# A change to a kernel

A Trainium2 kernel in raw Bass. Each change is traced through the code before it is run; then its result is given, and at the end why.

## The inputs

From the reference program:

~~~python
D_MODEL = 1024
BATCH = 1
SEQ = 256
DEPTH = 2
D_MIX = D_MODEL
HEAD_DIM = 64
RET_HEADS = 4
RET_WIDTH = RET_HEADS * HEAD_DIM
RET_CHUNK = 128
ROPE_BASE = 10000.0
NSA_HEADS = 8
NSA_KV_HEADS = 2
NSA_GROUP = NSA_HEADS // NSA_KV_HEADS
NSA_WIDTH = NSA_HEADS * HEAD_DIM
NSA_KV_WIDTH = NSA_KV_HEADS * HEAD_DIM
CMP_LEN = 32
CMP_STRIDE = 16
SEL_LEN = 64
N_SELECT = 16
WINDOW = 512
NSA_QBLOCK = 64
N_BRANCH = 3
FORCE_SCORE = 1.0e4
LRU_WIDTH = D_MIX - RET_WIDTH - NSA_WIDTH
LRU_BLOCKS = 4
LRU_BLOCK_DIM = LRU_WIDTH // LRU_BLOCKS
CONV_WIDTH = 4
LRU_C = 8.0
DEEPNORM_ALPHA = (2.0 * DEPTH) ** 0.25
DEEPNORM_BETA = (8.0 * DEPTH) ** -0.25
LN_EPS = 1e-5
IN_SIZES = (RET_WIDTH,) * 4 + (NSA_WIDTH,) + (NSA_KV_WIDTH,) * 6 + (NSA_WIDTH, NSA_HEADS * N_BRANCH, LRU_WIDTH, LRU_WIDTH)
D_IN = sum(IN_SIZES)
IN_SPLIT_POINTS = tuple(int(v) for v in np.cumsum(IN_SIZES)[:-1])
DEPTH_2 = 1
GRID_W = 64
CTX_LEN = 256
EPS = 1e-6
MLSTM_HEADS = 4
MLSTM_DH = 128
MLSTM_CHUNK = 128
def setup_inputs(seed=0):
    out = dict(first_inputs(seed))
    for name, value in second_inputs(seed + 1).items():
        if name != "x":
            out[name + "_2"] = value
    return out
def setup_inputs(seed=0):
    import zlib
    import numpy as np
    out = dict(_drawn_inputs(seed))
    spreads = {}
    factors = {'lru_b_a': 8.0,
     'lru_b_x': 8.0,
     'norm_mix_g_2': 3.138,
     'mlstm_norm_g_2': 16.994,
     'attn_q_norm_g_2': 8.0,
     'attn_k_norm_g_2': 8.0,
     'attn_sink_2': 8.0,
     'norm_ffn_g_2': 4.5}
    for name, (base, spread) in spreads.items():
        noise = np.random.default_rng([zlib.crc32(name.encode()), seed]).standard_normal(out[name].shape)
        drawn = base * np.exp(spread * noise) if base else spread * noise
        out[name] = __import__('jax').numpy.asarray(drawn.astype(out[name].dtype))
    for name, factor in factors.items():
        out[name] = (out[name] * factor).astype(out[name].dtype)
    return out
~~~

## The kernel

This version passes the check below. Parts that the changes do not touch are left out, as marked.

~~~python
import concourse.bass as bass
from concourse import mybir
from contextlib import ExitStack
import numpy as np
F32 = mybir.dt.float32
I32 = mybir.dt.int32
U32 = mybir.dt.uint32
ALU = mybir.AluOpType
ACT = mybir.ActivationFunctionType
AX = mybir.AxisListType
P = 128
D = 1024
KC = D // P
S = 256
TT = S // P
DEPTH = 2
HD = 64
EPS_LN = 1e-5
EPS_RMS = 1e-6
ALPHA = (2.0 * DEPTH) ** 0.25
NEG = -1e30
# ... lines 22 to 27 stand in the diff
K_SCALE = MD ** -0.5
SLOT = KC * 512
NW = 3
# ... lines 31 to 44 left out
C_ID = 0
# ... lines 46 to 54 left out
C_ANY = C_CMASK + TT * CMP_N
# ... lines 56 to 60 left out
V_LRU = 0
V_POS = V_LRU + DEPTH * 16
V_WG = V_POS + DEPTH * 2 * CMP_L
V_MG = V_WG + DEPTH * 2 * 2 * HD
# ... lines 65 to 67 left out
V_END = V_GFFN + KC
def constants():
# ... lines 70 to 83 left out
    half = HD // 2
# ... lines 85 to 89 left out
    ang_b = np.concatenate([(pos // 64).astype(np.float32)[:, None] * inv_b,
                            (pos % 64).astype(np.float32)[:, None] * inv_b], 1)
    for ang, cc, cs in ((ang_a, C_COSA, C_SINA), (ang_b, C_COSB, C_SINB)):
        cos, sin = np.cos(ang), np.sin(ang)
        for t in range(TT):
            r = slice(t * P, (t + 1) * P)
            c[:, cc + t * HD:cc + (t + 1) * HD] = np.concatenate([cos[r], cos[r]], 1)
            c[:, cs + t * HD:cs + (t + 1) * HD] = np.concatenate([-sin[r], sin[r]], 1)
    full = np.full((P, P), NEG)
# ... lines 99 to 101 left out
    for (d, t), m in masks.items():
        at = C_MM + (d * TT + t) * 512
        c[:, at:at + 512] = np.concatenate(m, 1)
    ends = np.arange(CMP_N) * CMP_S + CMP_L - 1
    for t in range(TT):
        tok = t * P + i
        ok = ends[None, :] <= tok[:, None]
        c[:, C_CMASK + t * CMP_N:C_CMASK + (t + 1) * CMP_N] = np.where(ok, 0.0, NEG)
# ... lines 110 to 114 left out
def view(ap, offset, dims):
    return bass.AP(ap.tensor, ap.offset + offset, [list(ap.ap[0])] + [list(d) for d in dims])
def every(ap, n, axis=1):
    dims = [list(d) for d in ap.ap]
    dims.insert(axis, [0, n])
    return bass.AP(ap.tensor, ap.offset, dims)
def program(nc, a, out):
# ... lines 122 to 131 left out
    with ctx:
        const = sb("const", C_END)
        par = sb("par", V_END)
# ... lines 135 to 145 left out
        def take(n, at=None):
            if at is None:
                at = used["a"]
                used["a"] += n
                assert used["a"] <= ARENA, used
            return arena[:, at:at + n]
        chunks = []
        for layer in range(DEPTH):
            mods = [("ada", 0, n) for n in ((0, 1), (3, 4))[layer]]
            chunks += [("w1", layer, 1), ("w1", layer, 0), ("w1", layer, 2), mods[0], ("w1", layer, 3), mods[1]]
            chunks += [("w1", layer, 4), ("cmp", layer, 0), ("w1", layer, 5), ("w1", layer, 6)]
# ... lines 157 to 173 left out
        bank_full = [sem(f"bank_full{b}") for b in range(NBANK + NACC)]
        bank_free = [sem(f"bank_free{b}") for b in range(NBANK + NACC)]
        ident = const[:, C_ID:C_ID + P]
# ... lines 177 to 183 stand in the diff
        retT = take(4 * S).rearrange("p (b s) -> p b s", b=4)
        ret_v = take(TT * S).rearrange("p (t c) -> p t c", t=TT)
        ret_g = take(TT * S).rearrange("p (t c) -> p t c", t=TT)
# ... lines 187 to 195 left out
        kT = take(2 * S).rearrange("p (b s) -> p b s", b=2)
        nsa_v = take(TT * 256).rearrange("p (t c) -> p t c", t=TT)
        nsa_gt = take(TT * 24).rearrange("p (t c) -> p t c", t=TT)
# ... lines 199 to 209 stand in the diff
        z = take(TT * D).rearrange("p (t d) -> p t d", t=TT)
        hc_x = z
        tmp_a = take(512)
# ... lines 213 to 331 left out
        for row, piece in plan:
# ... lines 333 to 346 left out
        sums = take_small(TT * 24).rearrange("p (t h b) -> p t h b", t=TT, h=8)
        gates3 = take_small(TT * 24).rearrange("p (t h b) -> p t h b", t=TT, h=8)
        coef = take_small(4).rearrange("p (g b) -> p g b", g=2)
        coef_c = take_small(8)
        cmax = take_small(8)
        sp4 = take_small(DEPTH * 2)
        hbias = take_small(DEPTH * 4)
# ... lines 354 to 390 left out
        def full(eng, name):
            j = jobs[name]
            eng.wait_ge(bank_full[j.bank], j.nth + 1)
            return psum[j.bank]
        def free(ins, name):
            ins.then_inc(bank_free[jobs[name].bank], 1)
        def taken(eng, name):
            j = jobs[name]
            eng.wait_ge(bank_free[j.bank], j.nth + 1)
        FIRST = ((1, 1), (2, 2), (4, 4), (8, 6), (8, 8))
        w_full = [sem(f"w_full{s}") for s in range(NW + 3)]
        def arrival(chunk):
# ... lines 403 to 408 stand in the diff
                return KC * GATED
            return SLOT
        def slot(chunk):
            s = place[chunk][0]
# ... lines 413 to 418 left out
            return wring[:, s * SLOT:s * SLOT + width(chunk)]
# ... lines 420 to 428 left out
        def _(pe):
            def job(name, kind="rot"):
                n = count[kind]
                count[kind] += 1
                bank, nth = (n % NBANK, n // NBANK) if kind == "rot" else (NBANK + n % NACC, n // NACC)
                jobs[name] = Done(bank, nth)
                if nth:
                    pe.wait_ge(bank_free[bank], nth)
                return psum[bank]
            def finish(ins, name):
                ins.then_inc(bank_full[jobs[name].bank], 1)
            def weights(chunk):
                s = place[chunk][0]
                pe.wait_ge(w_full[s], 16 * arrival(chunk))
                return slot(chunk)
            def w_used(chunk, name):
                chunk_last[chunk] = name
            def project(name, lhs, w, cols):
                bank = job(name)
# ... lines 448 to 450 left out
                finish(ins, name)
# ... lines 452 to 456 left out
            def context(n):
                if n < 4:
                    w = weights(("w2c", 0, 0)).rearrange("p (k c) -> p k c", k=KC)
                    bank = job(("mkc", n))
                    finish(project_t(bank, 0, w, n * P, hT[:, :, 0:S], S), ("mkc", n))
                    if n == 3:
                        w_used(("w2c", 0, 0), ("mkc", n))
                elif n < 8:
                    tt, half = divmod(n - 4, 2)
                    w = weights(("w2c", 0, 1)).rearrange("p (k c) -> p k c", k=KC)
                    project(("mvc", n), [hT[:, k, tt * P:(tt + 1) * P] for k in range(KC)], w[:, :, half * S:(half + 1) * S], S)
                    if n == 7:
                        w_used(("w2c", 0, 1), ("mvc", n))
            def values_and_gates(tt):
                w = weights(("w2", 0, 2)).rearrange("p (k c) -> p k c", k=KC)
                project(("akv", tt), [hT[:, k, tt * P:(tt + 1) * P] for k in range(KC)], w, GATED)
            def transposes(name, blocks):
                bank = job(name)
                for j, blk in enumerate(blocks):
                    rows_in = blk.ap[0][1]
                    cols = blk.ap[-1][1]
                    ins = pe.transpose(bank[0:cols, j * P:j * P + rows_in], blk, ident[0:rows_in, 0:rows_in])
                finish(ins, name)
# ... lines 480 to 482 left out
            for layer in range(DEPTH):
# ... lines 484 to 489 left out
                def query_rows(t):
                    w = weights(("w1", L, 1)).rearrange("p (k c) -> p k c", k=KC)
                    bank = job(("rqk", L, t))
# ... lines 493 to 496 left out
                    finish(ins, ("rqk", L, t))
                def first_query_rows():
                    w = slot(("w1", 0, 1)).rearrange("p (k c) -> p k c", k=KC)
                    two = [job(("rqk", 0, t)) for t in range(TT)]
                    for k in range(KC):
# ... lines 502 to 506 left out
                        for t in range(TT):
                            ins = pe.matmul(two[t][:, :], xT[:, k, t * P:(t + 1) * P], w[:, k, :], start=(k == 0), stop=(k == KC - 1))
                            if k == KC - 1:
                                finish(ins, ("rqk", 0, t))
                def lru_columns(t):
                    w = weights(("w1", L, 0)).rearrange("p (k c) -> p k c", k=KC)
                    bank = job(("lxg", L, t))
                    for b in range(4):
                        ins = project_t(bank, b * P, w, b * P, xT[:, :, t * P:(t + 1) * P], P)
                    finish(ins, ("lxg", L, t))
# ... lines 517 to 526 left out
                w_used(("w1", L, 1), ("rqk", L, 1))
                w_used(("w1", L, 0), ("lxg", L, 1))
                w = weights(("w1", L, 2)).rearrange("p (k c) -> p k c", k=KC)
                for j in range(2):
                    bank = job(("q", L, j))
                    for b in range(2):
                        ins = project_t(bank, b * S, w, (2 * j + b) * P, xT, S)
                    finish(ins, ("q", L, j))
                w_used(("w1", L, 2), ("q", L, 1))
                w = weights(("w1", L, 3)).rearrange("p (k c) -> p k c", k=KC)
                for j, name in enumerate(("kcvc", "kskw")):
                    bank = job((name, L))
                    for b in range(2):
                        ins = project_t(bank, b * S, w, (2 * j + b) * P, xT, S)
                    finish(ins, (name, L))
                w_used(("w1", L, 3), ("kskw", L))
# ... lines 543 to 545 left out
                for n, name in enumerate(("lr", "li")):
                    bank = job((name, L))
                    for b in range(2):
                        for s in range(2):
                            r = slice(s * HD, (s + 1) * HD)
                            at = V_WG + ((L * 2 + n) * 2 + b) * HD
                            ins = pe.matmul(bank[r, b * S:(b + 1) * S], par[r, at:at + HD], conv[r, b, :],
                                            start=True, stop=True)
                    finish(ins, (name, L))
                w = weights(("w1", L, 4)).rearrange("p (k c) -> p k c", k=KC)
# ... lines 556 to 579 stand in the diff
                    pe.wait_ge(sem("rot"), TT * L + t + 1)
                    transposes(("rT", L, t), [rot[:, t, j * P:(j + 1) * P] for j in range(4)])
                taken(pe, ("kc", L))
                for j in range(2):
                    taken(pe, ("q", L, j))
                for t in range(TT):
                    two = [job(("nc", L, t, g)) for g in range(2)]
                    for h in range(4):
                        for g in range(2):
                            r = slice(g * HD, (g + 1) * HD)
                            ins = pe.matmul(two[g][:, h * CMP_N:(h + 1) * CMP_N], qT[r, h, t * P:(t + 1) * P],
                                            kcT[r, :], start=True, stop=True)
                            if h == 3:
                                finish(ins, ("nc", L, t, g))
                for t in range(TT):
                    taken(pe, ("rT", L, t))
                for j, (s, t) in enumerate(((0, 0), (0, 1), (1, 1))):
                    two = [job(("rs", L, j, odd)) for odd in range(2)]
                    for n in range(2):
                        for odd in range(2):
                            r = slice(odd * HD, (odd + 1) * HD)
                            ins = pe.matmul(two[odd][:, n * P:(n + 1) * P], retT[r, 2 + n, s * P:(s + 1) * P],
                                            retT[r, n, t * P:(t + 1) * P], start=True, stop=True)
                            if n == 1:
                                finish(ins, ("rs", L, j, odd))
                project(("rvg", L, 1), [xT[:, k, P:2 * P] for k in range(KC)], w, 512)
                w_used(("w1", L, 5), ("rvg", L, 1))
                for j in range(3):
                    for odd in range(2):
                        taken(pe, ("rs", L, j, odd))
                for t in range(TT):
                    taken(pe, ("rvg", L, t))
                    bank = job(("ro", L, t))
# ... lines 613 to 618 left out
                    finish(ins, ("ro", L, t))
                taken(pe, ("kskw", L))
                def nsa_scores(p):
                    t, r = rounds[p]
                    nk = (t + 1) * P
                    for g in range(2):
                        half = slice(g * HD, (g + 1) * HD)
                        bank = job(("ns", L, 2 * p + g))
                        finish(pe.matmul(bank[:, 0:2 * nk].rearrange("p (b k) -> p b k", b=2),
# ... lines 628 to 635 left out
                def nsa_values(p):
                    t, r = rounds[p]
                    if r == 0:
                        job(("no", L, t), "acc")
                    bank = psum[jobs[("no", L, t)].bank]
                    for g in range(2):
                        taken(pe, ("nT", L, 2 * p + g))
                    last = 2 * (t + 1)
                    for n in range(last + 1):
# ... lines 645 to 651 stand in the diff
                                weight = of_pair(probsT, p, g)[:, (n - 1) * P:n * P]
                            ins = pe.matmul(bank[half, r * P:(r + 1) * P], v, weight, start=(n == 0), stop=(n == last))
                    if r == 3:
                        finish(ins, ("no", L, t))
                def gate_columns_t(piece):
                    w = weights(("w1", L, 6)).rearrange("p (k c) -> p k c", k=KC)
                    bank = job(("ng", L, piece))
                    finish(project_t(bank, 0, w, piece * P, xT, S), ("ng", L, piece))
                    if piece == 3:
                        w_used(("w1", L, 6), ("ng", L, 3))
# ... lines 662 to 664 left out
                def first_rows(q):
# ... lines 666 to 669 left out
                    w = weights(("wo", L, q // 2)).rearrange("p (k c) -> p k c", k=KC)
                    project(("wq", L, q), [yT[:, k, 0:P] for k in range(KC)], w[:, :, (q % 2) * S:(q % 2 + 1) * S], S)
                nsa_scores(0)
# ... lines 673 to 690 stand in the diff
                        nsa_scores(p + 2)
                    if p:
                        nsa_values(p - 1)
                    if p in gate_after[L]:
                        gate_columns_t(gate_after[L].index(p) + 1)
                    if L == DEPTH - 1 and p >= 2:
# ... lines 697 to 711 left out
                for half in range(2):
                    w = weights(("wo", L, half)).rearrange("p (k c) -> p k c", k=KC)
                    project(("wo", L, half), [yT[:, k, P:2 * P] for k in range(KC)], w, 512)
                    w_used(("wo", L, half), ("wo", L, half))
            hlT = hT[:, :, S:2 * S]
            for t in range(TT):
# ... lines 718 to 722 left out
                for c, name in ((4, "aq"), (5, "mog")):
                    w = weights(("w2", 0, c)).rearrange("p (k c) -> p k c", k=KC)
                    project((name, t), [hlT[:, k, t * P:(t + 1) * P] for k in range(KC)], w, 512)
            for c, name in ((4, "aq"), (5, "mog")):
                w_used(("w2", 0, c), (name, 1))
            values_and_gates(2)
            values_and_gates(3)
            w = weights(("w2", 0, 0)).rearrange("p (k c) -> p k c", k=KC)
            for j in range(2):
                bank = job(("mkl", j))
                for b in range(2):
                    ins = project_t(bank, b * S, w, (2 * j + b) * P, hlT, S)
                finish(ins, ("mkl", j))
            w_used(("w2", 0, 0), ("mkl", 1))
            for tt in range(4):
                taken(pe, ("akv", tt))
            for n, name in enumerate(("gi", "gf")):
                bank = job((name,))
                for tt in range(4):
                    ins = pe.transpose(bank[0:8, tt * P:(tt + 1) * P], gate_tok[:, tt, n * 8:(n + 1) * 8], ident)
                finish(ins, (name,))
            def latent_values(tt):
                w = weights(("w2", 0, 1)).rearrange("p (k c) -> p k c", k=KC)
                project(("mv", tt), [hT[:, k, tt * P:(tt + 1) * P] for k in range(KC)], w, 512)
            def mlstm_queries(j):
                w = weights(("w2", 0, 3)).rearrange("p (k c) -> p k c", k=KC)
                bank = job(("mq", j))
                for b in range(2):
                    ins = project_t(bank, b * S, w, (2 * j + b) * P, hlT, S)
                finish(ins, ("mq", j))
# ... lines 753 to 755 left out
            def attn_scores(p):
                t, r = rounds[p]
                for g in range(2):
                    half = slice(g * HD, (g + 1) * HD)
                    bank = job(("as", 2 * p + g))
                    finish(pe.matmul(bank[:, :], aqT[half, r, t * P:(t + 1) * P], akT[half, :], start=True, stop=True),
# ... lines 762 to 981 left out
        def _(sp):
# ... lines 983 to 989 left out
            for chunk in loads:
# ... lines 991 to 993 left out
                elif chunk == ("w2", 0, 2):
                    sp.wait_ge(sem("y_lru"), DEPTH)
# ... lines 996 to 1022 left out
                if chunk == ("w1", 0, 0):
                    sp.dma_start(par[:, :], a["par"]).then_inc(sem("in_const"), 16)
# ... lines 1025 to 1053 left out
                if chunk == ("w2", 0, 3):
                    sp.wait_ge(sem("x_next"), TT * DEPTH)
                    sp.dma_start(norm_g, a["norm_g"].to_broadcast([P, 512])).then_inc(sem("in_norm_g"), 16)
            for t in range(TT):
                for half in range(2):
                    c = slice(half * 512, (half + 1) * 512)
# ... lines 1060 to 1063 left out
        def _(act):
            def link(ins, name, counts={}):
                counts[name] = counts.get(name, 0) + 1
                ins.then_inc(sem(name), 1)
                act.wait_ge(sem(name), counts[name])
            def copy(dst, src, scale=1.0):
                return act.activation(dst, src, ACT.Copy, scale=scale)
            def values_and_gates(tt):
                bank = full(act, ("akv", tt))
                copy(akv[:, tt, :], bank[:, 0:256])
                free(copy(gate_tok[:, tt, :], bank[:, 256:GATED]), ("akv", tt))
# ... lines 1075 to 1083 left out
            def context(n):
                if n < 4:
                    bank = full(act, ("mkc", n))
                    free(copy(mkT[:, n, 0:S], bank[:, 0:S], K_SCALE), ("mkc", n))
                elif n < 8:
                    tt, half = divmod(n - 4, 2)
                    bank = full(act, ("mvc", n))
                    free(copy(mv[:, tt, half * S:(half + 1) * S], bank[:, 0:S]), ("mvc", n))
# ... lines 1092 to 1096 left out
            for L in range(DEPTH):
                for t, half in ((0, 0), (0, 1), (1, 0)) if L else ():
                    bank = full(act, ("xT", L, t, half))
                    free(copy(xT[:, 4 * half:4 * half + 4, t * P:(t + 1) * P], bank[:, :].rearrange("p (j s) -> p j s", j=4)),
# ... lines 1101 to 1108 left out
                for t in range(TT):
                    bank = full(act, ("lxg", L, t))
                    copy(lru_x[:, :, 3 + t * P:3 + (t + 1) * P], bank[:, 0:2 * P].rearrange("p (b s) -> p b s", b=2))
                    act.activation(tanh_buf[:, 0, t * 2 * P:(t + 1) * 2 * P], bank[:, 2 * P:4 * P], ACT.Tanh,
                                   scale=0.5).then_inc(sem("lg_tanh"), 1)
                for j in range(2):
                    bank = full(act, ("q", L, j))
                    free(copy(qT[:, 2 * j:2 * j + 2, :], bank[:, :].rearrange("p (b s) -> p b s", b=2), HD ** -0.5), ("q", L, j))
                bank = full(act, ("kskw", L))
                free(copy(kT, bank[:, :].rearrange("p (b s) -> p b s", b=2)), ("kskw", L))
# ... lines 1119 to 1124 left out
                for t in range(TT):
                    bank = full(act, ("vg", L, t))
                    copy(nsa_v[:, t, :], bank[:, 0:256])
                    free(act.activation(nsa_gt[:, t, :], bank[:, 256:280], ACT.Tanh, scale=0.5), ("vg", L, t))
                if L == DEPTH - 1:
                    act.wait_ge(sem("in_ctx"), 16)
                    for t in range(TT):
                        act.activation(hc_x[:, t, :], hc_x[:, t, :], ACT.Square,
# ... lines 1133 to 1142 stand in the diff
                def value_gate(t):
                    bank = full(act, ("rvg", L, t))
                    copy(ret_v[:, t, :], bank[:, 0:S])
# ... lines 1146 to 1149 left out
                for t in range(TT):
                    bank = full(act, ("rT", L, t))
                    free(copy(retT[:, :, t * P:(t + 1) * P], bank[:, :].rearrange("p (j s) -> p j s", j=4)), ("rT", L, t))
                for t in range(TT):
                    act.wait_ge(sem("cmp_sub"), TT * L + t + 1)
                    act.activation(cmp_s[:, t, :, :], cmp_s[:, t, :, :], ACT.Exp).then_inc(sem("cmp_probs"), 1)
# ... lines 1156 to 1178 left out
                def context_columns(half):
                    act.wait_ge(sem("ctx_scaled"), 1)
                    for k in range(4 * half, 4 * half + 4):
                        ins = act.activation(hT[:, k, 0:S], hT[:, k, 0:S], ACT.Identity, scale=modT[:, 1, k, 1:2],
# ... lines 1183 to 1192 stand in the diff
                    for g in range(2 if L == 0 else 1):
                        bank = full(act, ("nT", L, 2 * p + g))
                        free(copy(of_pair(probsT, p, g), bank[:, 0:n]), ("nT", L, 2 * p + g))
                    if p + 2 < len(rounds):
                        exps(p + 2)
                    if L == DEPTH - 1 and p < 2:
# ... lines 1199 to 1201 left out
                    if L == DEPTH - 1 and p >= 2:
                        if p == 2:
                            act.wait_ge(sem("y_lru"), DEPTH)
# ... lines 1205 to 1207 left out
                    if p in (4, 7):
                        t = rounds[p][1] // 3
                        bank = full(act, ("yT", L, t))
                        free(copy(yT[:, 0:2, t * P:(t + 1) * P],
                                  bank[:, 0:2 * P].rearrange("p (j s) -> p j s", j=2)), ("yT", L, t))
            for t in range(TT):
                act.wait_ge(sem("x_next"), TT * (DEPTH - 1) + t + 1)
# ... lines 1215 to 1226 left out
            for j in range(2):
                bank = full(act, ("mkl", j))
                free(copy(mkT[:, 2 * j:2 * j + 2, S:2 * S], bank[:, :].rearrange("p (b s) -> p b s", b=2), K_SCALE), ("mkl", j))
            for n, name in enumerate(("gi", "gf")):
                bank = full(act, (name,))
                free(act.activation(rows[n], bank[0:8, :], ACT.Identity, bias=par[0:8, V_MG + n:V_MG + n + 1]), (name,))
# ... lines 1233 to 1235 left out
            def latent_values(tt):
                bank = full(act, ("mv", tt))
                free(copy(mv[:, tt, :], bank[:, :]), ("mv", tt))
# ... lines 1239 to 1249 left out
            def mlstm_queries(j):
                bank = full(act, ("mq", j))
                free(copy(mqT[:, 2 * j:2 * j + 2, :], bank[:, :].rearrange("p (b s) -> p b s", b=2)), ("mq", j))
            def query_columns(t):
                bank = full(act, ("aqT", t))
                free(copy(aqT[:, :, t * P:(t + 1) * P], bank[:, :].rearrange("p (j s) -> p j s", j=4)), ("aqT", t))
            def attn_columns(p):
                bank = full(act, ("aT_", 2 * p))
                free(copy(softT[:, p % 2, 0:512], bank[:, :]), ("aT_", 2 * p))
            latent_values(2)
            bank = full(act, ("akT",))
            free(copy(akT, bank[:, :]), ("akT",))
# ... lines 1262 to 1328 left out
            def head_queries(h):
                bank = full(act, ("pq0", h))
                free(copy(pqT[:, 2 * h:2 * h + 2, 0:P], bank[:, 0:2 * P].rearrange("p (b s) -> p b s", b=2)), ("pq0", h))
            def head_scores(h):
                bank = full(act, ("ps0", h))
                free(copy(score[:, 0, 2 * h:2 * h + 2, :], bank[:, 0:2 * P].rearrange("p (b n) -> p b n", b=2)), ("ps0", h))
# ... lines 1335 to 1344 left out
            for g, size in enumerate(sizes):
                two = slice((g % 2) * GROUP, (g % 2) * GROUP + size)
# ... lines 1347 to 1353 left out
                for r in range(size):
# ... lines 1355 to 1357 left out
                    act.activation(diag[:, (at + r) % NDIAG, :], ident, ACT.Copy, scale=wcur[:, w:w + 1]).then_inc(sem("diag_ready"), 1)
# ... lines 1359 to 1378 left out
        def _(dve):
            counts = {}
            def link(ins, name="dve_step"):
                counts[name] = counts.get(name, 0) + 1
                ins.then_inc(sem(name), 1)
                dve.wait_ge(sem(name), counts[name])
            def tt(o, p, q, op):
                return dve.tensor_tensor(o, p, q, op)
# ... lines 1387 to 1398 left out
            def log1p_half(e, s, s2, yv):
# ... lines 1400 to 1402 left out
                link(tt(s2, s, s, ALU.mult))
                link(ts(yv, s2, ATANH[-1], ALU.mult))
                for c in reversed(ATANH[:-1]):
# ... lines 1406 to 1411 stand in the diff
                lam = lru_par[:, :, 14:16]
                def lb(v):
                    return v.rearrange("p (l b) -> p l b", l=DEPTH)
                link(ts(lb(lam_a), lam, -1.0, ALU.mult))
                link(tt(lb(lam_b), lb(lam_a), lam, ALU.max), "lam_abs")
                link(ts(hbias.rearrange("p (l b) -> p l b", l=DEPTH), lru_par[:, :, 10:14], 0.5, ALU.mult))
# ... lines 1418 to 1437 left out
            def add_bias(m0, m1):
                bias = par[:, V_ADA + m0 * KC:V_ADA + m1 * KC]
                v = modT[:, m0:m1, :, :].rearrange("p m k j -> p (m k) j")
                if m0 < 2:
                    link(stt(v, v, 0.5, every(bias, 2, 2), ALU.mult, ALU.add), "ada_bias")
                else:
                    link(stt(v[:, :, 0], v[:, :, 0], 0.5, bias, ALU.mult, ALU.add), "ada_bias")
            def gain(m, at, name):
                n = 2 if m < 2 else 1
                link(stt(modT[:, m, :, 0:n], modT[:, m, :, 0:n], 1.0, every(par[:, at:at + KC], n, 2), ALU.add, ALU.mult), name)
# ... lines 1448 to 1456 left out
            def rope(dst, src, n, cos, sin, name):
# ... lines 1458 to 1460 left out
                tt(v1, src, every(cos, n), ALU.mult)
                swapped = src.rearrange("p n (a d) -> p n a d", a=2)[:, :, ::-1, :]
                ins = tt(v2, swapped, every(sin.rearrange("p (a d) -> p a d", a=2), n), ALU.mult)
# ... lines 1464 to 1475 left out
            for L in range(DEPTH):
# ... lines 1477 to 1491 left out
                for w in range(4):
                    for b in range(2):
                        tap = par[:, pc + b * 4 + w:pc + b * 4 + w + 1]
                        src = lru_x[:, b, w:w + S]
                        if w == 0:
                            ins = ts(conv[:, b, :], src, tap, ALU.mult, par[:, pc + 8 + b:pc + 9 + b], ALU.add)
# ... lines 1498 to 1505 left out
                if L == 0:
                    dve.wait_ge(sem("cond_tanh"), 2)
                    for j in range(2):
# ... lines 1509 to 1517 stand in the diff
                    gain(1, V_GMIX, "mix_gain")
                modulation(4 if L else 1)
                if L == DEPTH - 1:
# ... lines 1521 to 1533 left out
                for t in range(TT):
                    taken(dve, ("vg", L, t))
                    link(ts(gates3[:, t, :, :].rearrange("p h b -> p (h b)"), nsa_gt[:, t, :], 1.0, ALU.add))
                    link(ts(gates3[:, t, :, 0], gates3[:, t, :, 0], const[:, C_ANY + t:C_ANY + t + 1], ALU.mult))
                def value_gate(t):
                    dve.wait_ge(sem("rg_tanh"), TT * L + t + 1)
                    bank = full(dve, ("rvg", L, t))
                    free(stt(ret_g[:, t, :], tanh_buf[:, 1 - t, 0:S], 1.0, bank[:, S:2 * S], ALU.add, ALU.mult), ("rvg", L, t))
                value_gate(0)
                for t in range(TT):
# ... lines 1544 to 1550 stand in the diff
                    link(tt(cmp_s[:, t, :, :], cmp_s[:, t, :, :], every(cmax, CMP_N, 2), ALU.subtract), "cmp_sub")
                for j in range(3):
                    at = C_DECAY + (4 * P if j == 1 else 0)
                    for odd in range(2):
                        bank = full(dve, ("rs", L, j, odd))
                        free(tt(ret_s[:, j, :].rearrange("p (n o s) -> p n o s", n=2, o=2)[:, :, odd, :],
                                bank[:, 0:2 * P].rearrange("p (n s) -> p n s", n=2),
                                const[:, at:at + 4 * P].rearrange("p (n o s) -> p n o s", n=2, o=2)[:, :, odd, :],
                                ALU.mult), ("rs", L, j, odd))
                value_gate(1)
                for t in range(TT):
# ... lines 1562 to 1568 stand in the diff
                    free(dve.tensor_copy(y[:, t, :], bank[:, 0:S]), ("ro", L, t))
                def lru_scan():
                    dve.wait_ge(sem("lru_sq"), L + 1)
# ... lines 1572 to 1576 left out
                def centre(t):
# ... lines 1578 to 1583 left out
                    link(tt(centred, heads, every(stat[:, 0:4], HD, 2), ALU.add))
# ... lines 1585 to 1588 left out
                def normalise(t):
# ... lines 1590 to 1592 left out
                    link(tt(squares, centred, every(rstd[:, 0:4], HD, 2), ALU.mult))
# ... lines 1594 to 1604 left out
                def nsa_max(p):
                    t, r = rounds[p]
                    nk = (t + 1) * P
                    for g in range(2):
# ... lines 1609 to 1611 left out
                        link(tt(b3[:, :, t * P:nk], b3[:, :, t * P:nk], every(const[:, C_TRIL:C_TRIL + P], 2), ALU.add))
                        link(dve.tensor_reduce(neg_max[:, i % 6, :], b3, AX.X, ALU.max, negate=True), "nsa_max")
                def nsa_scale(p):
# ... lines 1615 to 1618 left out
                    link(tt(coef, coef, gates3[:, t, r:8:4, 1:3], ALU.mult))
                    nk = (t + 1) * P
                    both = probs[:, p % 2, 0:4 * nk].rearrange("p (n k) -> p n k", n=4)
                    link(tt(both, both, every(coef.rearrange("p g b -> p (g b)"), nk, 2), ALU.mult), "nsa_scaled")
# ... lines 1623 to 1632 left out
                def first_rows(q):
# ... lines 1634 to 1636 left out
                    c = slice(q * S, (q + 1) * S)
# ... lines 1638 to 1641 left out
                if L == DEPTH - 1:
                    dve.wait_ge(sem("in_ctxT"), 16)
                    dve.wait_ge(sem("ctx_root"), 16)
                    link(tt(hT[:, :, 0:S], hT[:, :, 0:S], every(ctx_root, KC), ALU.mult), "ctx_scaled")
# ... lines 1646 to 2125 left out
def pack(w, n):
    k = w.shape[0] // P
    return np.ascontiguousarray(w.reshape(k, P, n, -1).transpose(2, 1, 0, 3)).reshape(n, P, -1)
def layout(i):
    f = {k: np.asarray(v) for k, v in i.items()}
    at = np.cumsum([0, 256, 256, 256, 256, 512, 128, 128, 128, 128, 128, 128, 512, 24, 256, 256])
    rq, rk, rv, rg, nq, nkc, nvc, nks, nvs, nkw, nvw, ng, ngl, lx, lg = [np.arange(p, q) for p, q in zip(at[:-1], at[1:])]
    pairs = nq.reshape(2, 4, HD).transpose(1, 0, 2).ravel()
    ng_pairs = ng.reshape(2, 4, HD).transpose(1, 0, 2).ravel()
    order = np.concatenate([lx, lg, rq, rk, pairs, nkc, nvc, nks, nkw, rv, rg, ng_pairs])
    out_rows = np.concatenate([np.arange(256), 256 + np.arange(512).reshape(2, 4, HD).transpose(1, 0, 2).ravel(), np.arange(768, 1024)])
    a = {"x": f["x"][0], "const": constants()}
# ... lines 2138 to 2145 stand in the diff
    for l in range(DEPTH):
        c = V_LRU + l * 16
        for b in range(2):
            r = slice(b * P, (b + 1) * P)
            par[:, c + 4 * b:c + 4 * b + 4] = f["lru_conv_w"][l][:, r].T
            for j, name in enumerate(("lru_conv_b", "lru_b_a", "lru_b_x", "lru_lambda")):
                par[:, c + 8 + 2 * j + b] = f[name][l][r]
        for b in range(2):
            c = V_POS + (l * 2 + b) * CMP_L
            pos = f["nsa_cmp_pos"][l, b].T
            par[:, c:c + CMP_L] = np.concatenate([pos, pos], 0)
        for n, name in enumerate(("lru_w_a", "lru_w_x")):
            for b in range(2):
                c = V_WG + ((l * 2 + n) * 2 + b) * HD
                par[:, c:c + HD] = f[name][l][2 * b:2 * b + 2].reshape(P, HD)
    mg = f["b_mgates_2"][0].reshape(2, 2, MH)
    par[0:8, V_MG] = mg[:, 0].ravel()
    par[0:8, V_MG + 1] = mg[:, 1].ravel()
    par[:, V_ADA:V_GMIX] = f["b_ada_2"][0].reshape(6 * KC, P).T
    par[:, V_GMIX:V_GFFN] = f["norm_mix_g_2"][0].reshape(KC, P).T
    par[:, V_GFFN:V_END] = f["norm_ffn_g_2"][0].reshape(KC, P).T
    a["par"] = par
    a["ctx"] = f["ctx_2"][0]
    a["ctxT"] = np.ascontiguousarray(a["ctx"].T.reshape(KC, P, S).transpose(1, 0, 2))
    a["cond"] = np.stack([f["c_2"][0], f["c_ctx_2"]])
    a["ada"] = np.ascontiguousarray(f["w_ada_2"][0].T.reshape(12, 4, P, D).transpose(0, 2, 1, 3)).reshape(12, P, -1)
    w = f["w_in_2"][0]
    at = np.cumsum([0, 512, 512, 512, 512, 16, 512, 128, 128, 1024, 1024])
    mq, mk, mv, mo, mg, aq, ak, av, gm, ga = [np.arange(p, q) for p, q in zip(at[:-1], at[1:])]
    mg = mg.reshape(2, 2, MH)
    order = np.concatenate([mk, mv, mq, aq, mo, gm[:512], ga[:512], gm[512:], ga[512:]])
    a["w2"] = pack(w[:, order], 9)
    a["w2b"] = pack(w[:, np.concatenate([ak, av, mg[:, 0].ravel(), mg[:, 1].ravel()])], 1)[0]
    a["norm_g"] = f["mlstm_norm_g_2"]
    a["q_g"], a["k_g"], a["sink"] = f["attn_q_norm_g_2"], f["attn_k_norm_g_2"], f["attn_sink_2"]
    a_rows = np.arange(512).reshape(2, 4, HD).transpose(1, 0, 2).ravel()
    a["br"] = pack(np.concatenate([f["w_branch_m_2"][0], f["w_branch_a_2"][0][a_rows]], 0), 2)
    a["wo2"] = pack(f["w_out_2"][0], 2)
    a["pq"] = pack(f["peer_w_query_2"][0], 4)
    a["sk"] = np.ascontiguousarray(f["peer_sub_keys_2"][0].transpose(3, 0, 1, 2)).reshape(P, 16 * NKEY)
    a["peer_uv"] = np.concatenate([f["peer_u_2"][0], f["peer_v_2"][0]], 1)
    return a
def kernel(**inputs):
# ... lines 2189 to 2196 left out
    return r.results[0]["result"].reshape(1, S, D)
~~~

## The check

Each version is built for the chip and then run in the instruction-level simulator with its race detector on. The run must end, and the outputs must be finite and agree with the reference within bounds. A version can fail by a data race, a semaphore race, a deadlock, NaN or inf, wrong values, a read of memory that it has not written, or a refusal by the build. The simulator fills memory that was never written with NaN and refuses most reads of bytes that still belong to an earlier tile.

## Change 1, to the kernel above

~~~diff
--- before.py
+++ after.py
@@ -22,6 +22,7 @@
 CMP_N = 15
 CMP_L = 32
 CMP_S = 16
+CMP_P = 32
 LRU_C = 8.0
 MH = 4
 MD = 128
@@ -177,7 +178,9 @@
         x3 = x[:, :].rearrange("p (t d) -> p t d", t=TT)
         hT = hT_all[:, :].rearrange("p (k s) -> p k s", k=KC)
         xT = hT[:, :, S:2 * S]
-        blocksT = take(2 * CMP_L * CMP_N).rearrange("p (b l n) -> p b l n", b=2, l=CMP_L)
+        key_blocks = take(CMP_S * 2 * CMP_N).rearrange("p (l g n) -> p l g n", l=CMP_S, g=2)
+        value_pad = take(CMP_S * 2 * CMP_P).rearrange("p (l c) -> p l c", l=CMP_S)
+        value_blocks = value_pad.rearrange("p l (g n) -> p l g n", g=2)[:, :, :, 0:CMP_N]
         lru_x = take(2 * (S + 3)).rearrange("p (b s) -> p b s", b=2)
         lru_gate = take(2 * S).rearrange("p (b s) -> p b s", b=2)
         rot = take(TT * 512).rearrange("p (t c) -> p t c", t=TT)
@@ -199,11 +202,12 @@
         gT = take(4 * S).rearrange("p (r s) -> p r s", r=4)
         probs = take(2 * D).rearrange("p (j c) -> p j c", j=2)
         ret_s = probs.rearrange("p j c -> p (j c)")[:, 0:3 * 512].rearrange("p (j c) -> p j c", j=3)
-        cmp_s = take(TT * 8 * CMP_N).rearrange("p (t h n) -> p t h n", t=TT, h=8)
+        cmp_pad = take(TT * 8 * CMP_P).rearrange("p (t h n) -> p t h n", t=TT, h=8)
+        cmp_s = cmp_pad[:, :, :, 0:CMP_N]
         probsT = take(2 * D).rearrange("p (j c) -> p j c", j=2)
-        cmpT = take(TT * 8 * P).rearrange("p (t h s) -> p t h s", t=TT, h=8)
+        cmpT = take(TT * 2 * P).rearrange("p (t a s) -> p t a s", t=TT, a=2)
         kcT = take(CMP_N)
-        vc = take(P)
+        vc = take(HD)
         y = take(TT * S).rearrange("p (t c) -> p t c", t=TT)
         yT = take(KC * S).rearrange("p (k s) -> p k s", k=KC)
         ln_gb = take(2 * D).rearrange("p (j d) -> p j d", j=2)
@@ -403,6 +407,8 @@
             s, nth = place[chunk]
             return nth + (0 if s == place[("w1", 0, 1)][0] else 1)
         def width(chunk):
+            if chunk[0] == "cmp":
+                return 2 * CMP_S * HD
             if chunk[0] == "w1" and chunk[2] == 4:
                 return KC * 280
             if chunk[0] == "w2" and chunk[2] == 2:
@@ -556,24 +562,18 @@
                 for t in range(TT):
                     project(("vg", L, t), [xT[:, k, t * P:(t + 1) * P] for k in range(KC)], w, 280)
                 w_used(("w1", L, 4), ("vg", L, 1))
-                w = weights(("cmp", L, 0)).rearrange("p (b l e) -> p b l e", b=2, l=CMP_L)
+                w = weights(("cmp", L, 0)).rearrange("p (b l e) -> p b l e", b=2, l=CMP_S)
                 taken(pe, ("kcvc", L))
                 bank = job(("kc", L))
-                for l in range(CMP_L):
-                    for g in range(2):
-                        r = slice(g * HD, (g + 1) * HD)
-                        ins = pe.matmul(bank[r, 0:CMP_N], w[r, 0, l, :], blocksT[r, 0, l, :],
-                                        start=(l == 0), stop=(l == CMP_L - 1))
+                for l in range(CMP_S):
+                    ins = pe.matmul(bank[0:HD, 0:2 * CMP_N], w[:, 0, l, :], key_blocks[:, l, :, :],
+                                    start=(l == 0), stop=(l == CMP_S - 1))
                 finish(ins, ("kc", L))
-                vc_bank = [job(("vc", L, g)) for g in range(2)]
-                for l in range(CMP_L):
-                    for g in range(2):
-                        r = slice(g * HD, (g + 1) * HD)
-                        ins = pe.matmul(vc_bank[g][0:CMP_N, 0:HD], blocksT[r, 1, l, :], w[r, 1, l, :],
-                                        start=(l == 0), stop=(l == CMP_L - 1))
-                        if l == CMP_L - 1:
-                            finish(ins, ("vc", L, g))
-                w_used(("cmp", L, 0), ("vc", L, 1))
+                bank = job(("vc", L))
+                for l in range(CMP_S):
+                    ins = pe.matmul(bank[0:2 * CMP_P, 0:HD], value_pad[:, l, :], w[:, 1, l, :], start=(l == 0), stop=(l == CMP_S - 1))
+                finish(ins, ("vc", L))
+                w_used(("cmp", L, 0), ("vc", L))
                 w = weights(("w1", L, 5)).rearrange("p (k c) -> p k c", k=KC)
                 project(("rvg", L, 0), [xT[:, k, 0:P] for k in range(KC)], w, 512)
                 for t in range(TT):
@@ -645,7 +645,8 @@
                         for g in range(2):
                             half = slice(g * HD, (g + 1) * HD)
                             if n == 0:
-                                v, weight = vc[0:CMP_N, half], cmpT[0:CMP_N, t, 4 * g + r, :]
+                                at = CMP_P * (2 * (r % 2) + g)
+                                v, weight = vc[at:at + CMP_N, :], cmpT[at:at + CMP_N, t, r // 2, :]
                             else:
                                 b, s = divmod(n - 1, t + 1)
                                 v = nsa_v[:, s, b * P + g * HD:b * P + (g + 1) * HD]
@@ -673,18 +674,12 @@
                 nsa_scores(1)
                 for t in range(TT):
                     pe.wait_ge(sem("cmp_scaled"), TT * L + t + 1)
-                    for half in range(2):
-                        bank = job(("cT", L, t, half))
-                        for j in range(4):
-                            ins = pe.transpose(bank[0:CMP_N, j * P:(j + 1) * P], cmp_s[:, t, 4 * half + j, :], ident)
-                        finish(ins, ("cT", L, t, half))
+                    transposes(("cT", L, t), [cmp_pad[:, t, 4 * a:4 * a + 4, :].rearrange("p h n -> p (h n)") for a in range(2)])
                 gate_columns_t(0)
-                for g in range(2):
-                    taken(pe, ("vc", L, g))
+                taken(pe, ("vc", L))
                 for t in range(TT):
                     taken(pe, ("vg", L, t))
-                    for half in range(2):
-                        taken(pe, ("cT", L, t, half))
+                    taken(pe, ("cT", L, t))
                 for p in range(len(rounds)):
                     nsa_transposes(p)
                     if p + 2 < len(rounds):
@@ -1133,10 +1128,11 @@
                                        accum_out=sumsq[:, t:t + 1]).then_inc(sem("rms_sq"), 1)
                         act.wait_ge(sem("rms_sq"), t + 1)
                 bank = full(act, ("kc", L))
-                free(copy(kcT, bank[:, 0:CMP_N]), ("kc", L))
-                for g in range(2):
-                    bank = full(act, ("vc", L, g))
-                    free(copy(vc[0:CMP_N, g * HD:(g + 1) * HD], bank[0:CMP_N, 0:HD]), ("vc", L, g))
+                copy(kcT[0:HD, :], bank[0:HD, 0:CMP_N])
+                free(copy(kcT[HD:P, :], bank[0:HD, CMP_N:2 * CMP_N]), ("kc", L))
+                bank = full(act, ("vc", L))
+                copy(vc[0:HD, :], bank[0:HD, 0:HD])
+                free(copy(vc[HD:P, :], bank[0:HD, 0:HD]), ("vc", L))
                 act.wait_ge(sem("lru_la"), L + 1)
                 act.activation(lru_a, lru_r, ACT.Exp).then_inc(sem("lru_a"), 1)
                 act.activation(lru_t, lru_r, ACT.Tanh).then_inc(sem("lru_a"), 1)
@@ -1183,10 +1179,8 @@
                                              bias=modT[:, 0, k, 1:2])
                     ins.then_inc(sem("ctx_columns"), 1)
                 for t in range(TT):
-                    for half in range(2):
-                        bank = full(act, ("cT", L, t, half))
-                        free(copy(cmpT[0:CMP_N, t, 4 * half:4 * half + 4, :],
-                                  bank[0:CMP_N, :].rearrange("p (j s) -> p j s", j=4)), ("cT", L, t, half))
+                    bank = full(act, ("cT", L, t))
+                    free(copy(cmpT[:, t, :, :], bank[:, 0:2 * P].rearrange("p (a s) -> p a s", a=2)), ("cT", L, t))
                 gate_tanh(0)
                 for p in range(len(rounds)):
                     n = 2 * (rounds[p][0] + 1) * P
@@ -1406,6 +1400,8 @@
                     link(stt(yv, yv, c, s2, ALU.add, ALU.mult))
                 link(stt(yv, yv, 1.0, s, ALU.add, ALU.mult))
             link(dve.memset(lru_x[:, :, 0:3], 0.0), "lru_pad")
+            dve.memset(cmp_pad, 0.0)
+            dve.memset(value_pad, 0.0)
             def preamble():
                 dve.wait_ge(sem("in_const"), 32)
                 lru_par = par[:, V_LRU:V_LRU + DEPTH * 16].rearrange("p (l c) -> p l c", l=DEPTH)
@@ -1509,9 +1505,14 @@
                         link(stt(cond[j], cond_tmp[j], 1.0, cond[j], ALU.add, ALU.mult))
                 modulation(3 if L else 0)
                 bank = full(dve, ("kcvc", L))
-                for b in range(2):
-                    ins = tt(blocksT[:, b, :, :], view(bank[:, :], b * S, [[1, CMP_L], [CMP_S, CMP_N]]),
-                             every(par[:, V_POS + (L * 2 + b) * CMP_L:V_POS + (L * 2 + b + 1) * CMP_L], CMP_N, 2), ALU.add)
+                for late in range(2):
+                    to = slice(late * HD, (late + 1) * HD)
+                    for g in range(2):
+                        r = slice(g * HD, (g + 1) * HD)
+                        for b in range(2):
+                            at = V_POS + (L * 2 + b) * CMP_L + late * CMP_S
+                            ins = tt((key_blocks, value_blocks)[b][to, :, g, :], view(bank[r, :], b * S + late * CMP_S, [[1, CMP_S], [CMP_S, CMP_N]]),
+                                     every(par[r, at:at + CMP_S], CMP_N, 2), ALU.add)
                 free(ins, ("kcvc", L))
                 if L:
                     add_bias(0, 2)
@@ -1544,7 +1545,7 @@
                     cm = const[:, C_CMASK + t * CMP_N:C_CMASK + (t + 1) * CMP_N]
                     for g in range(2):
                         bank = full(dve, ("nc", L, t, g))
-                        free(tt(cmp_s[:, t, 4 * g:4 * g + 4, :], bank[:, 0:4 * CMP_N].rearrange("p (h n) -> p h n", h=4),
+                        free(tt(cmp_s[:, t, g::2, :], bank[:, 0:4 * CMP_N].rearrange("p (h n) -> p h n", h=4),
                                 every(cm, 4), ALU.add), ("nc", L, t, g))
                         taken(dve, ("nc", L, t, g))
                     link(dve.tensor_reduce(cmax, cmp_s[:, t, :, :], AX.X, ALU.max))
@@ -1562,7 +1563,8 @@
                     dve.wait_ge(sem("cmp_probs"), TT * L + t + 1)
                     link(dve.tensor_reduce(sums[:, t, :, 0], cmp_s[:, t, :, :], AX.X, ALU.add))
                     link(dve.reciprocal(coef_c, sums[:, t, :, 0]))
-                    link(tt(coef_c, coef_c, gates3[:, t, :, 0], ALU.mult))
+                    link(tt(coef_c.rearrange("p (r g) -> p r g", r=4), coef_c.rearrange("p (r g) -> p r g", r=4),
+                            gates3[:, t, :, 0].rearrange("p (g r) -> p r g", g=2), ALU.mult))
                     link(tt(cmp_s[:, t, :, :], cmp_s[:, t, :, :], every(coef_c, CMP_N, 2), ALU.mult), "cmp_scaled")
                 for t in range(TT):
                     bank = full(dve, ("ro", L, t))
@@ -2138,8 +2140,8 @@
     a["xT"] = np.ascontiguousarray(a["x"].T.reshape(KC, P, S).transpose(1, 0, 2))
     a["w1"] = np.stack([pack(f["w_in"][l][:, order], 6) for l in range(DEPTH)])
     a["w1b"] = np.stack([pack(f["w_in"][l][:, np.concatenate([nvs, nvw, ngl])], 1)[0] for l in range(DEPTH)])
-    cw = f["nsa_cmp_w"].reshape(DEPTH, 2, CMP_L, HD, HD).transpose(0, 3, 1, 2, 4).reshape(DEPTH, HD, -1)
-    a["cmp"] = np.ascontiguousarray(np.concatenate([cw, cw], 1))
+    cw = f["nsa_cmp_w"].reshape(DEPTH, 2, 2, CMP_S, HD, HD).transpose(0, 2, 4, 1, 3, 5)
+    a["cmp"] = np.ascontiguousarray(cw).reshape(DEPTH, P, -1)
     a["wo"] = np.stack([pack(f["w_out"][l][out_rows], 2) for l in range(DEPTH)])
     a["ln_g"], a["ln_b"] = f["ln_g"], f["ln_b"]
     par = np.zeros((P, V_END), np.float32)
~~~

### Trace

1. The hunks in order.
- `CMP_P = 32` is new.
- `blocksT` (960 columns) becomes `key_blocks` (480) and `value_pad` (1024), with `value_blocks` as its view.
- `cmp_s` becomes a view of `cmp_pad` (512 columns). `cmpT` goes from 2048 to 512 columns, `vc` from 128 to 64.
- `width` gives 2048 for a "cmp" chunk.
- PE: `kc` and `vc` become 16 full-height matmuls each; `vc` takes one bank in place of two.
- PE: `nsa_values` indexes `vc` and `cmpT` by quadrant; `cT` takes one bank per `t` in place of two.
- ACT: two copies each into `kcT` and `vc`, and one copy per `t` into `cmpT`.
- DVE: two memsets; eight `kcvc` adds in place of two; heads interleaved in `cmp_s`; the gate product is reordered.
- Host: `a["cmp"]` is repacked.

2. Space. `key_blocks` plus `value_pad` add 544 columns and `cmp_pad` adds 272; `cmpT` gives back 1536 and `vc` 64. The net is 784 columns fewer, so the arena assert is no nearer. Lines 213 to 331, which place later overlays, are left out.

3. Weights. The host axes become (layer, b, late, l, d, e), transposed to (layer, late, d, b, l, e). Partition is `late*64 + d` and column is `(b*16 + l)*64 + e`, which is 2*16*64 = 2048 and equals `width`. PE reads `"p (b l e)"` with l=16, so no column past 2047 is read. The transfer line itself is left out.

4. The `kcvc` adds. The input view starts at `b*S + late*16`, with steps 1 over 16 and 16 over 15. For b=0, late=0 the last column is 15 + 224 = 239; for b=1, late=1 it is 256 + 16 + 239 = 511, inside the bank. Block n and offset l read token `16n + l + 16*late`, which is right for a 32-token block with stride 16. The position is `par[r, at:at+16]` with `at` shifted by 16 when late. Outputs go to partitions `to`, inputs come from `r`: with late=1, g=0 the inputs start at 0 and the output at 64. Is that shift a hazard? Only one input is in SBUF (`par`), the other is in PSUM, so the Trainium skill's VectorE hang with two SBUF inputs in different quadrants does not arise. All four (late, g) pairs are written for both b, so 128 partitions and both groups are filled.

5. Key matmuls. K=128 covers both halves of the block, and 16 accumulating steps with `start` at l=0 replace 32. Output is `bank[0:64, 0:30]`, moving operand `[128, 2, 15]` with group step 15, so 30 contiguous columns. The output is written as one dimension of 30 and the moving operand as two. Element counts agree and the order is the same; `nsa_scores` does spell its output as three dimensions, so a shape check of the builder remains a small doubt. ACT copies columns 0:15 to `kcT[0:64]` and 15:30 to `kcT[64:128]`; the `nc` matmuls read `kcT[r, :]` by group, which matches. Only the second copy frees the bank, and ScalarE is strict FIFO by the Trainium skill.

6. Value matmuls. The stationary operand is `value_pad[:, l, :]`, 64 columns, so bank row is `32*g + n`. Who writes columns 15:32 of each group? `dve.memset(value_pad, 0.0)`; the adds write only 0:15, so the pad stays 0 in both layers on the printed lines. The memset carries no semaphore. DVE then runs the linked `preamble` and other linked steps, and the `kcvc` add that frees the bank lies behind it on the same FIFO queue. PE waits `taken(pe, ("kcvc", L))` before reading. The adds over the memset region also follow those linked waits, so overwriting is ordered.

7. `vc` is copied to partitions 0:64 and again to 64:128, all from `bank[0:64, 0:64]`, written in full. Rows are then `64*c + 32*g + n` for copy c.

8. Compressed scores. `cmp_s[:, t, g::2, :]` takes rows r=0..3 at head index `2r+g`; the PSUM source has h=r. Sums and `coef_c` follow `(r g)`. The gate is `gates3[:, t, :, 0]` split as `(g r)`, original index `4g+r`, reordered to `r g`. For r=3, g=1: `coef_c` index 7 meets gate 7; for r=1, g=0: index 2 meets gate 1. `nsa_scale` uses `r:8:4` for the same heads, so the numbering agrees. The product is linked before its use.

9. Transposes. `cmp_pad[:, t, 4a:4a+4, :]` flattens to 128 contiguous columns; `transposes` gets rows 128 and cols 128. Row is `32*(h%4)+n`, block `a=h//4`. With h=2r+g, `a` is `r//2` and the row base is `32*(2*(r%2)+g)`, exactly `at`. First, r=0, g=0: at=0, a=0. Middle, r=1, g=1: at=96, a=0. Last, r=3, g=1: at=96, a=1. Pad columns come from `dve.memset(cmp_pad, 0.0)`, long before `cmp_scaled`; the later subtract, Exp and multiply touch only 0:15. ACT copies `bank[:, 0:256]`, all written.

10. Does the n=0 matmul collide? Both operands start at the same partition, 0, 32, 64 or 96, with K=15. These are starts that the Trainium skill names as legal row tiles. Two unordered TensorE writes from different row tiles of one tiling mode into one bank and quadrant would collide. For r=0, g=0 uses row tile 0 and writes partitions 0:64; g=1 uses row tile 32 and writes 64:128, so quadrants differ. The next write into either half is n=1 with K=128, which spans every row group; the preceding write of that half, n=last of the earlier round, is also K=128. No pair of differing small row tiles meets one quadrant.

11. Bank rotation. `vc` drops one job and `cT` two per layer. Job n waits for the job NBANK earlier; removing jobs moves that one further back in program order, so the wait is looser. Names agree on both sides: `("vc", L)` and `("cT", L, t)` are finished by PE, waited for with `full` and freed by ACT, and taken by PE. Each is freed once. No wait count is left behind.

12. Reuse in layer 1. `vc`, `cmpT` and `key_blocks` are rewritten at the same points of the program, behind the new layer's banks, which depend on the previous layer's output. The removed blocks carried only bank waits, replaced by waits on the fewer new banks.

13. Weighing. No fault is established. The riskiest new access is the n=0 matmul at quadrant `at`, closed by `at = CMP_P * (2 * (r % 2) + g)` against the `g::2` head order and by the separate output halves. Remaining doubt lies in the unprinted overlays and in the 30 against 2 x 15 shape. The forecast is a pass.

Verdict before the run: it passes the check (chance of passing: 81 in 100).

### Result

The version failed with a data race.

~~~text
PsumBankConflict: PSUM bank conflict (core 0): PE WRITE(bank6) and the earlier PE WRITE(bank6) both use PSUM bank 6, partitions 0-31, and nothing orders them: the earlier instruction is PE instruction #301 and engine PE is only synchronized with PE instructions through #299. PSUM collision: two Tensor Engine matmuls from different row tiles (stationary operands at SBUF partitions 0 and 64, tiling mode 32x64) write the same PSUM bank quadrant (partitions 0-63 and 0-63) without ordering. The PE array runs different row tiles of one tiling mode concurrently; on trn2 this is NRT error 1004 (PSUM_COLLISION) at 4 or more fp32 columns per matmul and silently wrong sums at 1-2 columns.
Prior Instruction I-440 :  PE Matmult wait:S[bank_free2]>=7 out=[dt.float32@bank6_set:[[512, 64], [1, 128]]] in=[dt.float32@arena_set+17430:[[28540, 15], [1, 128]], dt.float32@arena_set+17957:[[28540, 15], [1, 64]]] start_tensor_calc=True stop_tensor_calc=False tile_size=(32, 64) tile_position=(0, 0) 
Current Instruction I-469 :  PE Matmult wait:S[bank_free1]>=8 out=[dt.float32@bank6_set+128:[[512, 64], [1, 128]]] in=[dt.float32@arena_set+1843990:[[28540, 15], [1, 128]], dt.float32@arena_set+1844517:[[28540, 15], [1, 64]]] start_tensor_calc=True stop_tensor_calc=False tile_size=(32, 64) tile_position=(64, 0) 
~~~

## Trying a fix

The prior write is I-440: 15 rows at partition 0, `tile_position=(0, 0)`, bank6 columns from 0, so r=0, g=0. The current I-469 has offset 1843990 = 64*28540 + 17430, partition 64, and columns from 128: r=1, g=0. Both write partitions 0-63 of the accumulator. The line `at = CMP_P * (2 * (r % 2) + g)` created these differing row tiles. K=128 matmuls lie between, as step 10 argued, but they supply no completion wait; the transposes taken for round 1 were issued before round 0's values. The same holds at 32 against 96 for g=1, and likely for every later round and layer. The repair must put all writes of one bank quadrant on one row tile. Zero-extended value rows allow K=128 without a PE stall and keep the packed transposes.

~~~diff
--- before.py
+++ after.py
@@ -208,5 +208,5 @@
         cmpT = take(TT * 2 * P).rearrange("p (t a s) -> p t a s", t=TT, a=2)
         kcT = take(CMP_N)
-        vc = take(HD)
+        vc = take(4 * HD).rearrange("p (c e) -> p c e", c=4)
         y = take(TT * S).rearrange("p (t c) -> p t c", t=TT)
         yT = take(KC * S).rearrange("p (k s) -> p k s", k=KC)
@@ -646,6 +646,5 @@
                             half = slice(g * HD, (g + 1) * HD)
                             if n == 0:
-                                at = CMP_P * (2 * (r % 2) + g)
-                                v, weight = vc[at:at + CMP_N, :], cmpT[at:at + CMP_N, t, r // 2, :]
+                                v, weight = vc[:, 2 * (r % 2) + g, :], cmpT[:, t, r // 2, :]
                             else:
                                 b, s = divmod(n - 1, t + 1)
@@ -1132,6 +1131,8 @@
                 free(copy(kcT[HD:P, :], bank[0:HD, CMP_N:2 * CMP_N]), ("kc", L))
                 bank = full(act, ("vc", L))
-                copy(vc[0:HD, :], bank[0:HD, 0:HD])
-                free(copy(vc[HD:P, :], bank[0:HD, 0:HD]), ("vc", L))
+                for quad in range(4):
+                    to, src = CMP_P * quad, CMP_P * (quad % 2)
+                    ins = copy(vc[to:to + CMP_P, quad, :], bank[src:src + CMP_P, 0:HD])
+                free(ins, ("vc", L))
                 act.wait_ge(sem("lru_la"), L + 1)
                 act.activation(lru_a, lru_r, ACT.Exp).then_inc(sem("lru_a"), 1)
@@ -1403,4 +1404,5 @@
             dve.memset(cmp_pad, 0.0)
             dve.memset(value_pad, 0.0)
+            dve.memset(vc, 0.0)
             def preamble():
                 dve.wait_ge(sem("in_const"), 32)
~~~

Every `nsa_values` matmul now contracts 128 rows, so no two row tiles meet in an accumulator quadrant. Rows outside the chosen quadrant meet zeros in `vc`, and `cmpT` is written in full with finite values. The memset precedes the `kcvc` release, which PE and then ACT follow. `vc` grows by 192 columns, leaving the arena 592 below the kernel before the change. The main risk is an unprinted overlay touching the zeros; a hidden later fault is also possible. Chance of passing: 82 in 100.

The patched version failed with a data race.

~~~text
RaceCondition: Single-core race (core 0)
READ(arena) without proper synchronization with prior op WRITE(arena) that updates w_full5 to 16, but this READ only waited on w_full5 >= 0. The prior op is SDMA packets on HWDGE queue of SP (qSPDynamicHW) engines 0,1,2,3,4,5,6,7,8,9,10,11,12,13,14,15 (#46 on engine 0).
Prior Instruction I-3637 :  SP DMACopy wait:S[y_lru]>=2 out=[dt.float32@arena_set+5120:[[28540, 128], [1, 2176]]] in=[dt.float32@w2b_in_set:[[2176, 128], [1, 2176]]] queue=qSPDynamicHW mode=Copy oob_is_err=True cce_op=AluOpType.bypass single_packet=False ant_dge_precooked=True  update:S[w_full5]+=16
[cut]
~~~

### A second try, on top of the first

The PSUM conflict is gone; a fault that it hid now shows. I-3637 loads 2176 columns into arena columns 5120 to 7295 after `y_lru` reaches 2. The reader's line is cut: it waited for w_full5 only to 0, so it is likely not a weight read. `blocksT` took 960 columns; `key_blocks` plus `value_pad` take 1504, so every later tile moved up by 544. If `blocksT` opens the arena, `ret_g` moved from 4550-5061 to 5094-5605, under that load, and `normalise` likely reads it. `y_lru` was no guard for `ret_g`. The repair must restore all later offsets. The freed `cmpT` space holds `cmpT`, `cmp_pad` and `value_pad` exactly: 512+512+1024 = 2048. `vc` splits between its old 128 columns and the vacated 240 of `cmp_s`. Their zeros are renewed each layer.

~~~diff
--- before.py
+++ after.py
@@ -179,7 +179,5 @@
         hT = hT_all[:, :].rearrange("p (k s) -> p k s", k=KC)
         xT = hT[:, :, S:2 * S]
-        key_blocks = take(CMP_S * 2 * CMP_N).rearrange("p (l g n) -> p l g n", l=CMP_S, g=2)
-        value_pad = take(CMP_S * 2 * CMP_P).rearrange("p (l c) -> p l c", l=CMP_S)
-        value_blocks = value_pad.rearrange("p l (g n) -> p l g n", g=2)[:, :, :, 0:CMP_N]
+        key_blocks = take(2 * CMP_L * CMP_N)[:, 0:CMP_S * 2 * CMP_N].rearrange("p (l g n) -> p l g n", l=CMP_S, g=2)
         lru_x = take(2 * (S + 3)).rearrange("p (b s) -> p b s", b=2)
         lru_gate = take(2 * S).rearrange("p (b s) -> p b s", b=2)
@@ -203,10 +201,14 @@
         probs = take(2 * D).rearrange("p (j c) -> p j c", j=2)
         ret_s = probs.rearrange("p j c -> p (j c)")[:, 0:3 * 512].rearrange("p (j c) -> p j c", j=3)
-        cmp_pad = take(TT * 8 * CMP_P).rearrange("p (t h n) -> p t h n", t=TT, h=8)
+        vc_odd = take(TT * 8 * CMP_N)[:, 0:P]
+        probsT = take(2 * D).rearrange("p (j c) -> p j c", j=2)
+        packed = take(TT * 8 * P)
+        cmpT = packed[:, 0:512].rearrange("p (t a s) -> p t a s", t=TT, a=2)
+        cmp_pad = packed[:, 512:1024].rearrange("p (t h n) -> p t h n", t=TT, h=8)
         cmp_s = cmp_pad[:, :, :, 0:CMP_N]
-        probsT = take(2 * D).rearrange("p (j c) -> p j c", j=2)
-        cmpT = take(TT * 2 * P).rearrange("p (t a s) -> p t a s", t=TT, a=2)
+        value_pad = packed[:, 1024:2048].rearrange("p (l c) -> p l c", l=CMP_S)
+        value_blocks = value_pad.rearrange("p l (g n) -> p l g n", g=2)[:, :, :, 0:CMP_N]
         kcT = take(CMP_N)
-        vc = take(4 * HD).rearrange("p (c e) -> p c e", c=4)
+        vc = (take(P), vc_odd)
         y = take(TT * S).rearrange("p (t c) -> p t c", t=TT)
         yT = take(KC * S).rearrange("p (k s) -> p k s", k=KC)
@@ -646,5 +648,5 @@
                             half = slice(g * HD, (g + 1) * HD)
                             if n == 0:
-                                v, weight = vc[:, 2 * (r % 2) + g, :], cmpT[:, t, r // 2, :]
+                                v, weight = vc[r % 2][:, half], cmpT[:, t, r // 2, :]
                             else:
                                 b, s = divmod(n - 1, t + 1)
@@ -1133,5 +1135,6 @@
                 for quad in range(4):
                     to, src = CMP_P * quad, CMP_P * (quad % 2)
-                    ins = copy(vc[to:to + CMP_P, quad, :], bank[src:src + CMP_P, 0:HD])
+                    at = (quad % 2) * HD
+                    ins = copy(vc[quad // 2][to:to + CMP_P, at:at + HD], bank[src:src + CMP_P, 0:HD])
                 free(ins, ("vc", L))
                 act.wait_ge(sem("lru_la"), L + 1)
@@ -1402,7 +1405,4 @@
                 link(stt(yv, yv, 1.0, s, ALU.add, ALU.mult))
             link(dve.memset(lru_x[:, :, 0:3], 0.0), "lru_pad")
-            dve.memset(cmp_pad, 0.0)
-            dve.memset(value_pad, 0.0)
-            dve.memset(vc, 0.0)
             def preamble():
                 dve.wait_ge(sem("in_const"), 32)
@@ -1508,4 +1508,6 @@
                 modulation(3 if L else 0)
                 bank = full(dve, ("kcvc", L))
+                for pad in (cmp_pad, value_pad, vc[0], vc[1]):
+                    link(dve.memset(pad, 0.0))
                 for late in range(2):
                     to = slice(late * HD, (late + 1) * HD)
~~~

Tiles after the block buffers return to the offsets of the kernel before the change, and the arena total is equal to it, so fixed loads such as the one at 5120 meet the same neighbours again. The memsets follow `kcvc`, which PE fills after its earlier layer's reads, and each is linked before the adds. The risk is an unprinted overlay of the `cmpT` or `cmp_s` space at a time when those were idle, or a late value error. Chance of passing: 77 in 100.

The patched version passed the check.

The pass bears out the row-tile cure and this layout; it was not run on a chip. The second cause guesses at left-out lines. Given up: 15-row contractions and the 784 columns saved; renewing the zeros was untested alone. Corrections: "every later round": r=0 of t=1 opens a new `("no", L, t)` job. "every later tile moved up by 544": `probsT` moved 816, `y` went down 592. Neither "must": a wait, or `value_pad` placed later, could serve.

## Why change 1 failed

By the Trainium skill's PSUM page, different row tiles may not write one bank at the same time, and software has to synchronize them; the checker asks for a wait or an explicit drain between such writes of one tiling mode in one quadrant. Before the change both operands of every n=0 matmul began at partition 0, so only one small row tile occurred.

A real overlap on a chip would harm: error 1004 at this width. Whether the K=128 matmuls between already keep this pair apart there was not run.

The second fault likely follows another rule: a load into reused arena columns is safe only if it is ordered, here by its waits, after every reader and writer of the tile that lies there now. A wait chosen for the old neighbours says nothing of a tile that a changed size has pushed under the load. Before the change the offsets likely protected these lines; the reader and the placing lines are not printed.

The trace in hindsight. Step 10 listed the tiles 0, 32, 64 and 96 and knew the rule, but compared only neighbouring writes, and concluded "No pair of differing small row tiles meets one quadrant". It took a K=128 matmul between two small ones as ordering, which the checker did not. Setting r=0, g=0 beside r=1, g=0 in `at` and `half` shows the pair. The step then had to look for a wait or an explicit drain that covers PE's own earlier write: `("no", L, t)` is finished only at r=3, and all that PE had waited for by round 1's values, through #299 in the message, was issued before that write, #301. Step 13 repeated the error when it called this access closed by "the separate output halves": they keep g=0 apart from g=1, but not r=0 apart from r=1.

Step 2 counted the net 784 columns correctly, yet a total says nothing of the tiles between the enlarged buffers and the shrunken ones. A running offset would have shown 544 columns added in front of `lru_x` and the tiles after it. Steps 2 and 13 did name the unprinted overlays as open. The patched version returns these tiles to their old offsets and passed.

To carry over. When a change moves small matmul operands to other SBUF quadrants, list every row tile that writes each PSUM bank quadrant, whatever the columns, and require a semaphore path or an explicit drain between differing tiles of one tiling mode; under this checker a full-height matmul between them did not count as one. When it resizes buffers in a shared arena, recount the offset of each later tile, not only the total, against the loads and overlays that reuse the space.
